# A change to a kernel

A Trainium2 kernel in Tile for eight cores. Each change is traced through the code before it is run; then its result is given, and at the end why.

## The reference

~~~python
import jax, jax.numpy as jnp
from jax import lax
import numpy as np
D_MODEL = 1024
BATCH = 1
SEQ = 2048
DEPTH = 1
HEAD_DIM = 64
N_HEADS = D_MODEL // HEAD_DIM
N_HEADS_A = N_HEADS // 2
N_KV_A = N_HEADS_A // 4
N_HEADS_B = N_HEADS - N_HEADS_A
N_KV_B = N_HEADS_B // 4
D_FF = 4 * D_MODEL
GRID_W = 64
BLOCK = 128
WINDOW = 128
N_BUCKETS = 32
MAX_DISTANCE = 128
ROPE_THETA = 10000.0
EPS = 1e-6
NEG_INF = -1e30
IN_WIDTHS = (N_HEADS_A * HEAD_DIM, N_KV_A * HEAD_DIM, N_KV_A * HEAD_DIM,
             N_HEADS_B * HEAD_DIM, N_KV_B * HEAD_DIM, N_KV_B * HEAD_DIM)
IN_TOTAL = sum(IN_WIDTHS)
kernel_name = "hybrid_axial_global_window_sink_encoder"
def rmsnorm(x, g):
    xf = x.astype(jnp.float32)
    y = xf * lax.rsqrt(jnp.mean(xf * xf, axis=-1, keepdims=True) + EPS)
    return (y * g.astype(jnp.float32)).astype(x.dtype)
def _rope_half(x, ang):
    cos = jnp.cos(ang).astype(x.dtype)
    sin = jnp.sin(ang).astype(x.dtype)
    x1, x2 = jnp.split(x, 2, axis=-1)
    return jnp.concatenate([x1 * cos - x2 * sin, x2 * cos + x1 * sin], axis=-1)
def axial_rope(x, row, col):
    half = HEAD_DIM // 2
    nf = half // 2
    freqs = ROPE_THETA ** (-jnp.arange(nf, dtype=jnp.float32) / nf)
    ang_r = row.astype(jnp.float32)[:, None] * freqs[None, :]
    ang_c = col.astype(jnp.float32)[:, None] * freqs[None, :]
    return jnp.concatenate([_rope_half(x[..., :half], ang_r),
                            _rope_half(x[..., half:], ang_c)], axis=-1)
def t5_bucket(rel):
    nb = N_BUCKETS // 2
    ret = (rel > 0).astype(jnp.int32) * nb
    n = jnp.abs(rel)
    max_exact = nb // 2
    nf = jnp.maximum(n, 1).astype(jnp.float32)
    large = max_exact + (jnp.log(nf / max_exact) / np.float32(np.log(MAX_DISTANCE / max_exact))
                         * (nb - max_exact)).astype(jnp.int32)
    large = jnp.minimum(large, nb - 1)
    return ret + jnp.where(n < max_exact, n, large)
def global_axial_gqa(q, k, v, gq, gk):
    bsz, s_len = q.shape[0], q.shape[1]
    rows = s_len // GRID_W
    row = jnp.repeat(jnp.arange(rows, dtype=jnp.int32), GRID_W)
    col = jnp.tile(jnp.arange(GRID_W, dtype=jnp.int32), rows)
    q = rmsnorm(q, gq).transpose(0, 2, 1, 3)
    k = rmsnorm(k, gk).transpose(0, 2, 1, 3)
    v = v.transpose(0, 2, 1, 3)
    q = axial_rope(q, row, col)
    k = axial_rope(k, row, col)
    grp = N_HEADS_A // N_KV_A
    nblk = s_len // BLOCK
    qb = jnp.moveaxis(q.reshape(bsz, N_KV_A, grp, nblk, BLOCK, HEAD_DIM), 3, 0)
    scale = HEAD_DIM ** -0.5
    def one_block(qblk):
        s = jnp.einsum('bkgqd,bksd->bkgqs', qblk, k).astype(jnp.float32) * scale
        p = jax.nn.softmax(s, axis=-1).astype(v.dtype)
        return jnp.einsum('bkgqs,bksd->bkgqd', p, v)
    o = lax.map(one_block, qb)
    return o.transpose(1, 0, 4, 2, 3, 5).reshape(bsz, s_len, N_HEADS_A * HEAD_DIM)
def window_sink_gqa(q, k, v, sink, rel_table):
    bsz, s_len = q.shape[0], q.shape[1]
    grp = N_HEADS_B // N_KV_B
    nblk = s_len // BLOCK
    span = 3 * BLOCK
    qb = jnp.moveaxis(q.transpose(0, 2, 1, 3).reshape(bsz, N_KV_B, grp, nblk, BLOCK, HEAD_DIM), 3, 0)
    pad = ((0, 0), (0, 0), (BLOCK, BLOCK), (0, 0))
    kp = jnp.pad(k.transpose(0, 2, 1, 3), pad)
    vp = jnp.pad(v.transpose(0, 2, 1, 3), pad)
    a = jnp.arange(BLOCK, dtype=jnp.int32)
    c = jnp.arange(span, dtype=jnp.int32)
    rel = c[None, :] - BLOCK - a[:, None]
    band = jnp.abs(rel) <= WINDOW
    bias = rel_table[t5_bucket(rel)]
    bias = bias.transpose(2, 0, 1).reshape(N_KV_B, grp, BLOCK, span).astype(jnp.float32)
    sink_l = sink.reshape(N_KV_B, grp, 1).astype(jnp.float32)
    scale = HEAD_DIM ** -0.5
    def one_block(args):
        qblk, n = args
        start = n * BLOCK
        kblk = lax.dynamic_slice_in_dim(kp, start, span, axis=2)
        vblk = lax.dynamic_slice_in_dim(vp, start, span, axis=2)
        kpos = start - BLOCK + c
        valid = band & ((kpos >= 0) & (kpos < s_len))[None, :]
        s = jnp.einsum('bkgqd,bksd->bkgqs', qblk, kblk).astype(jnp.float32) * scale + bias
        s = jnp.where(valid, s, NEG_INF)
        m = jnp.maximum(jnp.max(s, axis=-1), sink_l)
        p = jnp.exp(s - m[..., None])
        denom = jnp.sum(p, axis=-1) + jnp.exp(sink_l - m)
        w = (p / denom[..., None]).astype(vblk.dtype)
        return jnp.einsum('bkgqs,bksd->bkgqd', w, vblk)
    o = lax.map(one_block, (qb, jnp.arange(nblk, dtype=jnp.int32)))
    return o.transpose(1, 0, 4, 2, 3, 5).reshape(bsz, s_len, N_HEADS_B * HEAD_DIM)
def setup_float32(seed: int = 0) -> dict:
    key = jax.random.key(0)
    ks = jax.random.split(key, 16)
    f32 = jnp.float32
    def gain(k, shape):
        return 1.0 + 0.02 * jax.random.normal(k, shape, f32)
    return {
        "x": jax.random.normal(ks[0], (BATCH, SEQ, D_MODEL), f32),
        "w_in": jax.random.normal(ks[1], (DEPTH, D_MODEL, IN_TOTAL), f32) * D_MODEL ** -0.5,
        "w_o": jax.random.normal(ks[2], (DEPTH, D_MODEL, D_MODEL), f32) * D_MODEL ** -0.5,
        "g_pre_mix": gain(ks[3], (DEPTH, D_MODEL)),
        "g_post_mix": gain(ks[4], (DEPTH, D_MODEL)),
        "q_norm_a": gain(ks[5], (DEPTH, HEAD_DIM)),
        "k_norm_a": gain(ks[6], (DEPTH, HEAD_DIM)),
        "sink_b": 0.5 * jax.random.normal(ks[7], (DEPTH, N_HEADS_B), f32),
        "rel_bias": 0.5 * jax.random.normal(ks[8], (N_BUCKETS, N_HEADS_B), f32),
        "g_pre_ffn": gain(ks[9], (DEPTH, D_MODEL)),
        "w_ffn_up": jax.random.normal(ks[10], (DEPTH, D_MODEL, D_FF), f32) * D_MODEL ** -0.5,
        "w_ffn_down": jax.random.normal(ks[11], (DEPTH, D_FF, D_MODEL), f32) * D_FF ** -0.5,
        "g_post_ffn": gain(ks[12], (DEPTH, D_MODEL)),
    }
def reference_float32(x, w_in, w_o, g_pre_mix, g_post_mix, q_norm_a, k_norm_a, sink_b, rel_bias,
              g_pre_ffn, w_ffn_up, w_ffn_down, g_post_ffn):
    bsz, s_len, _ = x.shape
    split_idx = [int(i) for i in np.cumsum(IN_WIDTHS)[:-1]]
    for l in range(DEPTH):
        h = rmsnorm(x, g_pre_mix[l])
        proj = h @ w_in[l]
        qa, ka, va, qb, kb, vb = jnp.split(proj, split_idx, axis=-1)
        qa = qa.reshape(bsz, s_len, N_HEADS_A, HEAD_DIM)
        ka = ka.reshape(bsz, s_len, N_KV_A, HEAD_DIM)
        va = va.reshape(bsz, s_len, N_KV_A, HEAD_DIM)
        qb = qb.reshape(bsz, s_len, N_HEADS_B, HEAD_DIM)
        kb = kb.reshape(bsz, s_len, N_KV_B, HEAD_DIM)
        vb = vb.reshape(bsz, s_len, N_KV_B, HEAD_DIM)
        out_a = global_axial_gqa(qa, ka, va, q_norm_a[l], k_norm_a[l])
        out_b = window_sink_gqa(qb, kb, vb, sink_b[l], rel_bias)
        mix = jnp.concatenate([out_a, out_b], axis=-1) @ w_o[l]
        x = x + rmsnorm(mix, g_post_mix[l])
        h = rmsnorm(x, g_pre_ffn[l])
        u = jax.nn.relu(h @ w_ffn_up[l])
        f = (u * u) @ w_ffn_down[l]
        x = x + rmsnorm(f, g_post_ffn[l])
    return x
_drawn_inputs = setup_float32
def setup_float32(seed=0):
    import zlib
    import numpy as np
    out = dict(_drawn_inputs(seed))
    spreads = {}
    factors = {'g_post_mix': 10.369,
     'q_norm_a': 8.0,
     'k_norm_a': 8.0,
     'sink_b': 64.0,
     'g_pre_ffn': 37.899,
     'g_post_ffn': 59.894}
    for name, (base, spread) in spreads.items():
        noise = np.random.default_rng([zlib.crc32(name.encode()), seed]).standard_normal(out[name].shape)
        drawn = base * np.exp(spread * noise) if base else spread * noise
        out[name] = __import__('jax').numpy.asarray(drawn.astype(out[name].dtype))
    for name, factor in factors.items():
        out[name] = (out[name] * factor).astype(out[name].dtype)
    return out
def setup_inputs():
    return {k: jnp.asarray(v).astype(jnp.bfloat16) for k, v in setup_float32(0).items()}
def reference(**inputs):
    out = reference_float32(**{k: v.astype(jnp.float32) for k, v in inputs.items()})
    return jax.tree.map(lambda v: v.astype(jnp.bfloat16), out)
~~~

## The kernel

This version passes the check below. Lines that stand in the diff are not repeated here, as marked.

~~~python
import numpy as np
import ml_dtypes
# ... lines 3 to 9 stand in the diff
AF = mybir.ActivationFunctionType
OP = mybir.AluOpType
AX = mybir.AxisListType
GROUPS = [list(range(8))]
EPS = 1e-6
NEG = -1e30
KSC = 256.0
WD_FREE = 2
def input_shard_spec():
    return {"x": (None, ("core_a", "core_b", "hbm"), None)}
def _rope_tables():
    freqs = 10000.0 ** (-np.arange(16, dtype=np.float64) / 16)
    s = np.arange(2048)
    ar = (s // 64)[:, None] * freqs[None, :]
    ac = (s % 64)[:, None] * freqs[None, :]
    c = np.concatenate([np.cos(ar), np.cos(ar), np.cos(ac), np.cos(ac)], 1)
    sn = np.concatenate([-np.sin(ar), np.sin(ar), -np.sin(ac), np.sin(ac)], 1)
    return np.stack([c, sn], 1).astype(np.float32)
def _bucket_onehot():
    e = np.zeros((33, 512), np.float32)
    i = np.arange(512)
    rel = i - 255
    n = np.abs(rel)
    nf = np.maximum(n, 1).astype(np.float32)
    large = 8 + (np.log(nf / np.float32(8)) / np.float32(np.log(16.0)) * 8).astype(np.int32)
    large = np.minimum(large, 15)
    b = (rel > 0) * 16 + np.where(n < 8, n, large)
    inb = n <= 128
    e[b[inb], i[inb]] = 1.0
    e[32, ~inb] = NEG
    return e.astype(ml_dtypes.bfloat16)
def _edge_masks():
    m = np.zeros((8, 128, 2), np.float32)
    m[0, :, 0] = NEG
    m[7, :, 1] = NEG
    return m
KB = 1024
def kernel(tc, ins, outs):
    nc = tc.nc
    V, A, G, T, SY = nc.vector, nc.scalar, nc.gpsimd, nc.tensor, nc.sync
    out = outs[0]
    rope_d = nc.inline_tensor(_rope_tables(), name="rope_tab")
# ... lines 52 to 58 stand in the diff
            tc.psum_pool(name="ps_t", bufs=2) as pst, \
            tc.psum_pool(name="ps_f", bufs=1) as psf, \
            tc.psum_pool(name="ps_v", bufs=1) as psv, \
            tc.sbuf_pool(name="work", bufs=2) as wk, \
            tc.sbuf_pool(name="map", bufs=1) as xp:
        cursor = [0]
        def xt(shape, dt, name, bufs=1, at=None):
            size = int(np.prod(shape[1:])) * (4 if dt == F32 else 2)
            size = (size + 31) // 32 * 32
            if at is None:
                at = cursor[0]
                cursor[0] += size * bufs
            return xp.tile(shape, dt, name=name, offset=at, bufs=bufs)
        def ftile(shape, dt=F32, name="f"):
            return psf.tile(shape, dt, name=name, tag="f")
        def stile(name="s"):
            return pss.tile([128, 2, 512], F32, name=name, tag="s")
        def ttile(shape, dt=F32, name="t"):
            return pst.tile(shape, dt, name=name, tag="st")
        A.preload_act_table_set("natural_log_exp_and_others")
        x = pp.tile([128, 2, 1024], BF, name="x")
        idh = pp.tile([128, 128], FH, name="idh")
        idb = pp.tile([128, 128], BF, name="idb")
        flip = pp.tile([128, 128], BF, name="flip")
        gpm = pp.tile([128, 1024], BF, name="gpm")
        gff = pp.tile([128, 1024], BF, name="gff")
        gpf = pp.tile([128, 1024], BF, name="gpf")
        snk = pp.tile([128, 8], BF, name="snk")
        snkp = pp.tile([128, 4, 2], F32, name="snkp")
        nsnkp = pp.tile([128, 4, 2], F32, name="nsnkp")
        eps = pp.tile([128, 1], F32, name="eps")
        x1 = [pp.tile([128, 1024], F32, name=f"x1_{t}") for t in range(2)]
        u2 = [pp.tile([128, 32, 128], BF, name=f"u2_{t}") for t in range(2)]
        h2T = [pp.tile([128, 8, 128], BF, name=f"h2T_{t}") for t in range(2)]
        evA = xt([128, 8, 772], FH, "evA")
        QA0 = [xt([128, 4, 128], FH, f"QA0_{t}") for t in range(2)]
        QA1 = [xt([128, 4, 128], FH, f"QA1_{t}") for t in range(2)]
        Qb = [xt([128, 4, 128], BF, f"Qb_{t}") for t in range(2)]
        Mx = [xt([128, 4, 128], FH, f"Mx_{t}") for t in range(2)]
        Kb = xt([128, 4, 128], BF, "Kb")
        Vb = xt([128, 4, 128], BF, "Vb")
        BT = xt([128, 8, 384], BF, "BT")
        BL = xt([128, 8, 128], BF, "BL")
        BR = xt([128, 8, 128], BF, "BR")
        att = [xt([128, 1024], BF, f"att_{t}") for t in range(2)]
        wo = xt([128, 8, 1024], BF, "wo")
        pbase = cursor[0]
        cursor[0] += 4 * KB + 3 * KB + 3 * KB
        ATT_END = cursor[0]
        def ptile(name="p"):
            return xp.tile([128, 512], BF, name=name, offset=pbase, bufs=4, tag="p")
        def petile(name="pe"):
            return xp.tile([128, 2, 384], BF, name=name, offset=pbase + 4 * KB, bufs=2, tag="pe")
# ... lines 112 to 121 stand in the diff
        rope = xt([128, 2, 2, 64], F32, "rope")
        gq = xt([128, 64], BF, "gq")
        gk = xt([128, 64], BF, "gk")
        gqs = xt([128, 64], BF, "gqs")
        gks = xt([128, 64], BF, "gks")
        edge = xt([128, 2], F32, "edge")
        oneh = xt([33, 512], BF, "oneh")
# ... lines 129 to 139 stand in the diff
        qr = xt([128, 2, 4, 2, 64], FH, "qr")
# ... lines 141 to 217 stand in the diff
        V.tensor_copy(stgB[:, 0:256], pk[:].rearrange("p t c -> p (t c)"))
        def swap_g(dst, g):
            for b in range(2):
# ... lines 221 to 259 stand in the diff
        A.copy(stgA[0:64, 0:256], pk[0:64].rearrange("p t c -> p (t c)"))
        V.tensor_copy(stgA[64:128, 256:512], pk[64:128].rearrange("p t c -> p (t c)"))
        with tc.collective(replica_groups=GROUPS, shared_outs=[evB[:], evA[:]], sems=2) as cc:
            sB, sA = cc.sems
            iB = cc.remote_dma_broadcast_einops(evB[:], stgB[:], remote_sem=sB, repeat="R p f -> S p R f")
            iA = cc.remote_dma_broadcast_einops(evA[:], stgA[:], remote_sem=sA, repeat="R p f -> S p R f")
            cc.wait_inc(sB, iB, acquire=[evB[:]])
            arrived = cc.wait_inc(sA, iA, acquire=[evA[:]])
# ... lines 268 to 301 stand in the diff
        V.tensor_copy(Vb[:, 3:4, :], evB[:, bass.ds(rgt, 1), 256:384])
        def after(inst, dep):
            tc.add_manual_dep(inst.ins, dep.ins.name,
                              mybir.DependencyInfo(mybir.DependencyClass.Sync, mybir.DependencyReason.DATA),
                              reason="bulk load behind the gather")
        after(SY.dma_start(out=wo[:], in_=ins["w_o"][0].rearrange("(k p) f -> p k f", p=128)), arrived)
        SY.dma_start(out=gpm[:], in_=ins["g_post_mix"][0].partition_broadcast(128))
        SY.dma_start(out=gff[:], in_=ins["g_pre_ffn"][0].partition_broadcast(128))
        wuv = ins["w_ffn_up"][0].rearrange("(k p) f -> p k f", p=128)
        wup = []
        for q in range(8):
            w = xt([128, 8, 512], BF, f"wup{q}", at=ATT_END + q * 8 * KB)
            after(SY.dma_start(out=w[:], in_=wuv[:, :, q * 512:(q + 1) * 512]), arrived)
            wup.append(w)
        SY.dma_start(out=gpf[:], in_=ins["g_post_ffn"][0].partition_broadcast(128))
        evA_bf = evA[:].bitcast(BF)
        def v_of(kt, s):
            c = 512 + (kt % 2) * 130 + s * 65
            return evA_bf[:, kt // 2, c:c + 65]
        def att_b(t):
            pv = psv.tile([128, 8, 64], F32, name="pvb", tag="pv")
            nm = wk.tile([128, 4, 2], F32, name="nmb")
            dn = wk.tile([128, 4, 2], F32, name="dnb")
            for g in range(4):
                sb = stile()
                for s in range(2):
                    lo = s * 64
                    T.matmul(sb[:, s, 0:384], lhsT=Qb[t][lo:lo + 64, g, :],
                             rhs=Kb[lo:lo + 64, t:t + 3, :], start=True, stop=False)
                for s in range(2):
                    h = s * 4 + g
                    if t == 0:
# ... lines 334 to 339 stand in the diff
                V.tensor_reduce(mx[:], sb[:, :, 0:384], AX.X, OP.max)
                V.scalar_tensor_tensor(out=nm[:, g, :], in0=mx[:], scalar=-1.0, in1=nsnkp[:, g, :],
                                       op0=OP.mult, op1=OP.min)
                pe = petile()
                for s in range(2):
                    A.activation(pe[:, s, :], sb[:, s, 0:384], AF.Exp, bias=nm[:, g, s:s + 1],
                                 accum_out=dn[:, g, s:s + 1])
                pt = ttile([128, 2, 3, 128], BF)
                for s in range(2):
                    for b in range(3):
                        T.transpose(pt[:, s, b, :], pe[:, s, b * 128:(b + 1) * 128], idb[:])
                pT = pTtile()
                if g % 2:
                    V.tensor_copy(pT[:], pt[:])
                else:
                    A.copy(pT[:], pt[:])
                for s in range(2):
                    for b in range(3):
                        T.matmul(pv[:, g * 2 + s, :], lhsT=pT[:, s, b, :], rhs=Vb[:, t + b, s * 64:(s + 1) * 64],
                                 start=(g == 0 and s == 0 and b == 0), stop=(g == 3 and s == 1 and b == 2),
                                 skip_group_check=True)
            es = wk.tile([128, 4, 2], F32, name="esb")
            V.tensor_tensor(es[:], snkp[:], nm[:], OP.add)
            A.activation(es[:], es[:], AF.Exp)
            V.tensor_tensor(dn[:], dn[:], es[:], OP.add)
            rec = wk.tile([128, 8], F32, name="recb")
            V.reciprocal(rec[:], dn[:].rearrange("p g s -> p (g s)"))
            V.tensor_tensor(att[t][:, 512:1024].rearrange("p (s g d) -> p g s d", s=2, d=64),
# ... lines 368 to 413 stand in the diff
                pt = ftile([128, 4, 128], BF)
                for k in range(4):
                    T.transpose(pt[:, k, :], att[t][:, (half * 4 + k) * 128:(half * 4 + k + 1) * 128], idb[:])
                V.tensor_copy(aT[:, half * 4:half * 4 + 4, :], pt[:])
            ps = stile()
            for i, k in enumerate((4, 5, 6, 7, 0, 1, 2, 3)):
                for n in range(2):
                    T.matmul(ps[:, n, :], lhsT=aT[:, k, :], rhs=wo[:, k, n * 512:(n + 1) * 512],
                             start=i == 0, stop=i == 7)
            psf_ = ps[:].rearrange("p n c -> p (n c)")
            jk = wk.tile([128, 1024], BF, name="jk", bufs=1)
            s2 = wk.tile([128, 1], F32, name="s2")
            A.activation(jk[:], psf_, AF.Square, accum_out=s2[:])
            rs = wk.tile([128, 1], F32, name="rs1")
            rstd(rs[:], s2[:], 1024)
            tmp = wk.tile([128, 1024], F32, name="tmp", bufs=1)
            V.scalar_tensor_tensor(out=tmp[:], in0=psf_, scalar=rs[:], in1=gpm[:], op0=OP.mult, op1=OP.mult)
            V.tensor_tensor(x1[t][:], tmp[:], x[:, t, :], OP.add)
            jk2 = wk.tile([128, 1024], BF, name="jk", bufs=1)
            s3 = wk.tile([128, 1], F32, name="s3")
            A.activation(jk2[:], x1[t][:], AF.Square, accum_out=s3[:])
            rs2 = wk.tile([128, 1], F32, name="rs2")
            rstd(rs2[:], s3[:], 1024)
            h2 = wk.tile([128, 1024], BF, name="h2", bufs=1)
            V.scalar_tensor_tensor(out=h2[:], in0=x1[t][:], scalar=rs2[:], in1=gff[:], op0=OP.mult, op1=OP.mult)
            pt = ftile([128, 8, 128], BF)
            for k in range(8):
                T.transpose(pt[:, k, :], h2[:, k * 128:(k + 1) * 128], idb[:])
            V.tensor_copy(h2T[t][:], pt[:])
        def ffn_up(t):
            for q in range(8):
                ps = ftile([128, 4, 128]) if (t == 0 or q % 3 == 0) else ttile([128, 4, 128])
                for f in range(4):
                    for k in range(8):
                        T.matmul(ps[:, f, :], lhsT=wup[q][:, k, f * 128:(f + 1) * 128], rhs=h2T[t][:, k, :],
                                 start=k == 0, stop=k == 7)
                r = wk.tile([128, 4, 128], BF, name="r")
                A.activation(r[:], ps[:], AF.Relu)
# ... lines 452 to 463 stand in the diff
            jk = wk.tile([128, 1024], BF, name="jk", bufs=1)
            s2 = wk.tile([128, 2], F32, name="s2t")
            for n in range(2):
                A.activation(jk[:, n * 512:(n + 1) * 512], ps[:, n, :], AF.Square, accum_out=s2[:, n:n + 1])
                V.tensor_tensor(fg[:, n, :], ps[:, n, :], gpf[:, n * 512:(n + 1) * 512], OP.mult)
            sm = wk.tile([128, 1], F32, name="sm")
            V.tensor_tensor(sm[:], s2[:, 0:1], s2[:, 1:2], OP.add)
            rs = wk.tile([128, 1], F32, name="rs1")
            rstd(rs[:], sm[:], 1024)
            o = wk.tile([128, 2, 512], BF, name="o")
            for n in range(2):
# ... lines 475 to 490 stand in the diff
        for c in range(8):
            at = ATT_END + 64 * KB + c * 8 * KB if c < WD_FREE else (c - WD_FREE) * 8 * KB
            w = xt([128, 4, 1024], BF, f"wdn{c}", at=at)
            SY.dma_start(out=w[:], in_=wdv[:, c * 4:(c + 1) * 4, :])
# ... lines 495 to 500 stand in the diff
~~~

## The check

Each version is built for the chip and then run in the instruction-level simulator with its race detector on. The run must end, and the outputs must be finite and agree with the reference within bounds. A version can fail by a data race, a semaphore race, a deadlock, NaN or inf, wrong values, a read of memory that it has not written, or a refusal by the build. The simulator fills memory that was never written with NaN and refuses most reads of bytes that still belong to an earlier tile. Tile gives a tile its slot at its first write; tiles of one tag take their slots in the order in which the code first writes them, while other ready work may be reordered; a deadlock over slots is found when the kernel is built.

## Change 1, to the kernel above

~~~diff
--- before.py
+++ after.py
@@ -3,7 +3,8 @@
 import concourse.bass as bass
 import concourse.tile as tile
 from concourse import mybir
-from concourse.kernels.custom_comms.mesh import tile_mesh_allgather_device
+from concourse.libnrt import PhysicalAddress
+from concourse.replica_groups import get_dma_mask_from_physical, logical_to_physical_core_id
 F32 = mybir.dt.float32
 BF = mybir.dt.bfloat16
 FH = mybir.dt.float16
@@ -52,7 +53,6 @@
     oneh_d = nc.inline_tensor(_bucket_onehot(), name="bucket_oh")
     edge_d = nc.inline_tensor(_edge_masks(), name="edge_mask")
     vt_d = nc.dram_tensor("vt_scratch", [8, 512], BF)
-    og_d = [nc.dram_tensor(f"og_scratch{t}", [8, 128, 1024], BF) for t in range(2)]
     pid = nc.partition_id()
     with tc.sbuf_pool(name="pers", bufs=1) as pp, \
             tc.psum_pool(name="ps_s", bufs=2) as pss, \
@@ -112,10 +112,10 @@
         def pTtile(name="pT"):
             return xp.tile([128, 2, 3, 128], BF, name=name, offset=pbase + 7 * KB, bufs=2, tag="pT")
         win = xt([128, 8, 1536], BF, "win")
-        wg = xt([128, 8, 1536], FH, "wg")
-        xT = [xt([128, 8, 128], BF, f"xT{t}") for t in range(2)]
+        xT = [xt([128, 8, 128], FH, f"xT{t}") for t in range(2)]
         g8 = xt([8, 128], BF, "g8")
         g8T = xt([128, 8], F32, "g8T")
+        dg = [xt([128, 128], FH, f"dg{t}") for t in range(2)]
         stgA = xt([128, 772], FH, "stgA")
         stgB = xt([128, 512], BF, "stgB")
         evB = xt([128, 8, 512], BF, "evB")
@@ -129,11 +129,11 @@
         taug = xt([33, 8], BF, "taug")
         vts = xt([8, 512], BF, "vts")
         warm = xt([128, 512], BF, "warm")
-        junk = xt([128, 1024], BF, "junk")
+        junk = xt([128, 2, 1024], BF, "junk")
         CQ = xt([128, 2, 64], F32, "CQ")
-        SQ = xt([128, 2, 64], F32, "SQ")
+        SQ = xt([128, 2, 8, 64], F32, "SQ")
         CK = xt([128, 2, 64], F32, "CK")
-        SK = xt([128, 2, 64], F32, "SK")
+        SK = xt([128, 2, 2, 64], F32, "SK")
         kr = xt([128, 2, 128], FH, "kr")
         kb = xt([128, 2, 128], BF, "kb")
         qbr = xt([128, 2, 4, 2, 64], BF, "qbr")
@@ -141,77 +141,73 @@
         sqf = xt([128, 2, 512], F32, "sqf")
         raf = xt([128, 2, 512], F32, "raf")
         rbf = xt([128, 2, 512], F32, "rbf")
+        sqk = xt([128, 2, 128], F32, "sqk")
+        rak = xt([128, 2, 128], F32, "rak")
+        rbk = xt([128, 2, 128], F32, "rbk")
         ss = xt([128, 2], F32, "ss")
         rx = xt([128, 2], F32, "rx")
-        rx8 = xt([128, 2], F32, "rx8")
         EARLY_END = cursor[0]
-        AQ = nc.scalar
         xin = ins["x"][0].rearrange("(t p) d -> p t d", p=128)
         wv = ins["w_in"][0].rearrange("(k p) f -> p k f", p=128)
-        SY.dma_start(out=x[:, 0, :], in_=xin[:, 0, :])
-        AQ.dma_start(out=g8[:], in_=ins["g_pre_mix"][0].rearrange("(k p) -> k p", p=128))
-        AQ.dma_start(out=taug[0:32, :], in_=ins["rel_bias"][:, :])
-        AQ.dma_start(out=oneh[:], in_=oneh_d[:, :])
-        SY.dma_start(out=x[:, 1, :], in_=xin[:, 1, :])
-        SY.dma_start(out=win[:, :, 0:256], in_=wv[:, :, 512:768])
-        SY.dma_start(out=win[:, :, 256:512], in_=wv[:, :, 1280:1536])
+        for t in range(2):
+            SY.dma_start(out=x[:, t, :], in_=xin[:, t, :])
+        SY.dma_start(out=g8[:], in_=ins["g_pre_mix"][0].rearrange("(k p) -> k p", p=128))
+        SY.dma_start(out=taug[0:32, :], in_=ins["rel_bias"][:, :])
+        SY.dma_start(out=oneh[:], in_=oneh_d[:, :])
+        for k in (0, 4):
+            SY.dma_start(out=win[:, k:k + 4, 0:256], in_=wv[:, k:k + 4, 512:768])
+            SY.dma_start(out=win[:, k:k + 4, 256:512], in_=wv[:, k:k + 4, 1280:1536])
         SY.dma_start(out=rope[:], in_=rope_d[bass.ds(pid * 256, 256), :, :].rearrange("(t p) a d -> p t a d", p=128))
         SY.dma_start(out=gk[:], in_=ins["k_norm_a"][0].partition_broadcast(128))
-        SY.dma_start(out=gq[:], in_=ins["q_norm_a"][0].partition_broadcast(128))
-        SY.dma_start(out=edge[:], in_=edge_d[bass.ds(pid, 1), :, :].rearrange("o p a -> (o p) a"))
-        SY.dma_start(out=win[:, :, 512:1024], in_=wv[:, :, 768:1280])
-        SY.dma_start(out=win[:, :, 1024:1536], in_=wv[:, :, 0:512])
-        SY.dma_start(out=snk[:], in_=ins["sink_b"][0].partition_broadcast(128))
         def make_ident(dst, base, step):
             G.memset(dst[:], 0.0)
             G.affine_select(out=dst[:], in_=dst[:], compare_op=OP.not_equal, fill=1.0,
                             base=base, pattern=[[step, 128]], channel_multiplier=1)
         V.memset(warm[:], 0.0)
+        G.memset(eps[:], EPS)
+        make_ident(idh, 0, -1)
         make_ident(idb, 0, -1)
-        make_ident(idh, 0, -1)
-        G.memset(eps[:], EPS)
-        G.memset(taug[32:33, :], 1.0)
+        G.memset(taug[:], 1.0)
         make_ident(flip, -127, 1)
         G.memset(stgA[64:128, 0:256], KSC)
         G.memset(stgA[0:64, 256:512], 0.0)
         G.memset(stgA[0:1, 256:512], KSC)
         G.memset(stgA[:, 512:772].bitcast(BF), 1.0)
-        for t in range(2):
-            G.memset(QA1[t][0:64], 0.0)
-            G.memset(Mx[t][:], 0.0)
         wps = ftile([128, 512], name="wps")
-        for i in range(12):
+        for i in range(6):
             T.matmul(wps[:], lhsT=warm[:, 0:128], rhs=warm[:], start=True, stop=True)
         def rstd(dst, ssq, n):
             A.activation(dst, ssq, AF.Ln, bias=eps[:], scale=1.0 / n)
             A.activation(dst, dst, AF.Exp, scale=-0.5)
-        for t in range(2):
-            pt = ttile([128, 8, 128], BF)
-            for k in range(8):
-                T.transpose(pt[:, k, :], x[:, t, k * 128:(k + 1) * 128], idb[:])
-            V.tensor_copy(xT[t][:], pt[:])
-            A.activation(junk[:], x[:, t, :], AF.Square, accum_out=ss[:, t:t + 1])
+        A.activation(junk[:, 0], x[:, 0, :], AF.Square, accum_out=ss[:, 0:1])
+        V.scalar_tensor_tensor(out=junk[:, 1], in0=x[:, 1, :], scalar=1.0, in1=x[:, 1, :],
+                               op0=OP.mult, op1=OP.mult, accum_out=ss[:, 1:2])
         pg = ftile([128, 8], BF, name="pg")
         T.transpose(pg[:], g8[:], idb[0:8, 0:8])
-        V.tensor_copy(g8T[:], pg[:])
-        rstd(rx[:], ss[:], 1024)
-        G.tensor_scalar_mul(rx8[:], rx[:], 0.125)
-        def scale_w(eng, c0, c1):
-            for k in range(8):
-                eng.tensor_scalar(wg[:, k, c0:c1], win[:, k, c0:c1], g8T[:, k:k + 1], None, OP.mult)
-        scale_w(V, 0, 256)
-        scale_w(V, 256, 512)
+        A.copy(g8T[:], pg[:])
+        for t in range(2):
+            rstd(rx[:, t:t + 1], ss[:, t:t + 1], 1024)
+            V.tensor_scalar(dg[t][:], idh[:], rx[:, t:t + 1], None, OP.mult)
+            for hf in range(2):
+                pt = ttile([128, 4, 128])
+                for k in range(4):
+                    kk = hf * 4 + k
+                    T.matmul(pt[:, k, :], lhsT=x[:, t, kk * 128:(kk + 1) * 128], rhs=dg[t][:], start=True, stop=True)
+                V.tensor_tensor(xT[t][:, hf * 4:hf * 4 + 4, :], pt[:],
+                                g8T[:, hf * 4:hf * 4 + 4].unsqueeze(2).to_broadcast([128, 4, 128]), OP.mult)
         def proj(c0):
             ps = stile()
-            for t in range(2):
-                for k in range(8):
-                    T.matmul(ps[:, t, :], lhsT=xT[t][:, k, :], rhs=wg[:, k, c0:c0 + 512], start=k == 0, stop=k == 7)
+            for k in range(8):
+                for t in range(2):
+                    T.matmul(ps[:, t, :], lhsT=xT[t][:, k, :], rhs=win[:, k, c0:c0 + 512], start=k == 0, stop=k == 7)
             return ps
         stA_bf = stgA[:].bitcast(BF)
         ps = proj(0)
-        for t in range(2):
-            A.activation(kb[:, t, :], ps[:, t, 256:384], AF.Copy, scale=rx[:, t:t + 1])
-            A.activation(stgB[:, 256 + t * 128:256 + (t + 1) * 128], ps[:, t, 384:512], AF.Copy, scale=rx[:, t:t + 1])
+        A.activation(sqk[:], ps[:, :, 0:128], AF.Square)
+        V.tensor_copy(kb[:], ps[:, :, 256:384])
+        A.copy(stgB[:, 256:512].rearrange("p (t c) -> p t c", t=2), ps[:, :, 384:512])
+        A.copy(stA_bf[:, 512:772].rearrange("p (t s d) -> p t s d", s=2, d=65)[:, :, :, 0:64],
+               ps[:, :, 128:256].rearrange("p t (s d) -> p t s d", d=64))
         pk = ttile([128, 2, 128], BF)
         for t in range(2):
             T.transpose(pk[:, t, :], kb[:, t, :], idb[:])
@@ -221,39 +217,23 @@
                 G.tensor_copy(dst[:].rearrange("p (a b c) -> p a b c", b=2, c=16)[:, :, b, :],
                               g[:].rearrange("p (a b c) -> p a b c", b=2, c=16)[:, :, 1 - b, :])
         swap_g(gks, gk)
-        for dst, g, a in ((CK, gk, 0), (SK, gks, 1)):
-            G.tensor_tensor(dst[:], rope[:, :, a, :], g[:].unsqueeze(1).to_broadcast([128, 2, 64]), OP.mult)
-        swap_g(gqs, gq)
-        G.tensor_scalar_mul(gq[:], gq[:], 0.125)
-        G.tensor_scalar_mul(gqs[:], gqs[:], 0.125)
-        for dst, g, a in ((CQ, gq, 0), (SQ, gqs, 1)):
-            G.tensor_tensor(dst[:], rope[:, :, a, :], g[:].unsqueeze(1).to_broadcast([128, 2, 64]), OP.mult)
-        def norm_rope(ps, t, nh, Ct, St, outv, add_eng):
-            n = nh * 64
-            sq, ra, rb = sqf[:, t, :n], raf[:, t, :n], rbf[:, t, :n]
-            A.activation(sq, ps, AF.Square, scale=rx[:, t:t + 1])
-            ms = wk.tile([128, 8], F32, name="ms")
-            V.tensor_reduce(ms[:, :nh], sq.rearrange("p (h d) -> p h d", d=64), AX.X, OP.add)
-            V.tensor_tensor(ra.rearrange("p (h d) -> p h d", d=64), ps.rearrange("p (h d) -> p h d", d=64),
-                            Ct.unsqueeze(1).to_broadcast([128, nh, 64]), OP.mult)
-            pv4 = ps.rearrange("p (h a b c) -> p h a b c", a=2, b=2, c=16)
-            rb4 = rb.rearrange("p (h a b c) -> p h a b c", a=2, b=2, c=16)
-            s4 = St.rearrange("p (a b c) -> p a b c", b=2, c=16)
-            for b in range(2):
-                for a in range(2):
-                    V.tensor_tensor(rb4[:, :, a, b, :], pv4[:, :, a, 1 - b, :],
-                                    s4[:, a, b, :].unsqueeze(1).to_broadcast([128, nh, 16]), OP.mult)
-            rs = wk.tile([128, 8], F32, name="rs")
-            rstd(rs[:, :nh], ms[:, :nh], 64)
-            V.tensor_scalar(rs[:, :nh], rs[:, :nh], rx[:, t:t + 1], None, OP.mult)
-            add_eng.tensor_tensor(ra, ra, rb, OP.add)
-            add_eng.tensor_tensor(outv, ra.rearrange("p (s g d) -> p s g d", s=2, d=64),
-                                  rs[:, :nh].rearrange("p (s g) -> p s g", s=2).unsqueeze(3)
-                                  .to_broadcast([128, 2, nh // 2, 64]), OP.mult)
-        for t in range(2):
-            norm_rope(ps[:, t, 0:128], t, 2, CK[:, t], SK[:, t], kr[:, t].rearrange("p (s g d) -> p s g d", s=2, d=64), V)
-            A.activation(stA_bf[:, 512 + t * 130:512 + (t + 1) * 130].rearrange("p (s d) -> p s d", d=65)[:, :, 0:64],
-                         ps[:, t, 128:256].rearrange("p (s d) -> p s d", d=64), AF.Copy, scale=rx[:, t:t + 1])
+        G.tensor_tensor(CK[:], rope[:, :, 0, :], gk[:].unsqueeze(1).to_broadcast([128, 2, 64]), OP.mult)
+        for h in range(2):
+            G.tensor_tensor(SK[:, :, h, :], rope[:, :, 1, :], gks[:].unsqueeze(1).to_broadcast([128, 2, 64]), OP.mult)
+        ms = wk.tile([128, 4], F32, name="msk")
+        V.tensor_reduce(ms[:], sqk[:].rearrange("p t (h d) -> p (t h) d", d=64), AX.X, OP.add)
+        rsk = wk.tile([128, 4], F32, name="rsk")
+        rstd(rsk[:], ms[:], 64)
+        kview = ps[:, :, 0:128]
+        V.tensor_tensor(rak[:].rearrange("p t (h d) -> p t h d", d=64), kview.rearrange("p t (h d) -> p t h d", d=64),
+                        CK[:].unsqueeze(2).to_broadcast([128, 2, 2, 64]), OP.mult)
+        for b in range(2):
+            V.tensor_tensor(rbk[:].rearrange("p t (g b c) -> p t g b c", b=2, c=16)[:, :, :, b, :],
+                            kview.rearrange("p t (g b c) -> p t g b c", b=2, c=16)[:, :, :, 1 - b, :],
+                            SK[:].rearrange("p t h (a b c) -> p t (h a) b c", b=2, c=16)[:, :, :, b, :], OP.mult)
+        V.tensor_tensor(rak[:], rak[:], rbk[:], OP.add)
+        V.tensor_tensor(kr[:].rearrange("p t (h d) -> p (t h) d", d=64), rak[:].rearrange("p t (h d) -> p (t h) d", d=64),
+                        rsk[:].unsqueeze(2).to_broadcast([128, 4, 64]), OP.mult)
         pk = ttile([128, 2, 128], FH)
         for t in range(2):
             T.transpose(pk[:, t, :], kr[:, t, :], idh[:])
@@ -268,34 +248,63 @@
         pvt = ftile([8, 512])
         T.matmul(pvt[:], lhsT=taug[:], rhs=oneh[:], start=True, stop=True)
         A.copy(vts[:], pvt[:])
-        AQ.dma_start(out=vt_d[:, :], in_=vts[:])
-        AQ.dma_start(out=BT[:], in_=bass.AP(vt_d, 0, [[1, 128], [512, 8], [1, 384]]))
-        G.tensor_scalar(BL[:], BT[:, :, 0:128], edge[:, 0:1], None, OP.add)
-        G.tensor_scalar(BR[:], BT[:, :, 256:384], edge[:, 1:2], None, OP.add)
+        SY.dma_start(out=vt_d[:, :], in_=vts[:])
+        SY.dma_start(out=win[:, :, 512:1024], in_=wv[:, :, 768:1280])
+        SY.dma_start(out=BT[:], in_=bass.AP(vt_d, 0, [[1, 128], [512, 8], [1, 384]]))
+        SY.dma_start(out=win[:, :, 1024:1536], in_=wv[:, :, 0:512])
+        SY.dma_start(out=gq[:], in_=ins["q_norm_a"][0].partition_broadcast(128))
+        SY.dma_start(out=edge[:], in_=edge_d[bass.ds(pid, 1), :, :].rearrange("o p a -> (o p) a"))
+        SY.dma_start(out=snk[:], in_=ins["sink_b"][0].partition_broadcast(128))
+        swap_g(gqs, gq)
+        G.tensor_scalar_mul(gq[:], gq[:], 0.125)
+        G.tensor_scalar_mul(gqs[:], gqs[:], 0.125)
+        G.tensor_tensor(CQ[:], rope[:, :, 0, :], gq[:].unsqueeze(1).to_broadcast([128, 2, 64]), OP.mult)
+        for t in range(2):
+            G.tensor_tensor(SQ[:, t], rope[:, t, 1, :].unsqueeze(1).to_broadcast([128, 8, 64]),
+                            gqs[:].unsqueeze(1).to_broadcast([128, 8, 64]), OP.mult)
         G.tensor_copy(snkp[:], snk[:].rearrange("p (s g) -> p g s", s=2))
         G.tensor_scalar_mul(nsnkp[:], snkp[:], -1.0)
-        scale_w(V, 512, 1024)
+        for t in range(2):
+            G.memset(QA1[t][0:64], 0.0)
+            G.memset(Mx[t][:], 0.0)
         ps = proj(512)
         for t in range(2):
             A.activation(qbr[:, t].rearrange("p g s d -> p s g d"),
-                         ps[:, t].rearrange("p (s g d) -> p s g d", s=2, d=64), AF.Copy, scale=rx8[:, t:t + 1])
+                         ps[:, t].rearrange("p (s g d) -> p s g d", s=2, d=64), AF.Copy, scale=0.125)
             pq = ttile([128, 4, 128], BF)
             for g in range(4):
                 T.transpose(pq[:, g, :], qbr[:, t, g].rearrange("p s d -> p (s d)"), idb[:])
             V.tensor_copy(Qb[t][:], pq[:])
-        scale_w(G, 1024, 1536)
         ps = proj(1024)
         for t in range(2):
-            norm_rope(ps[:, t, :], t, 8, CQ[:, t], SQ[:, t], qr[:, t].rearrange("p g s d -> p s g d"), (V, G)[t])
+            pst_ = ps[:, t, :]
+            A.activation(sqf[:, t], pst_, AF.Square)
+            ms = wk.tile([128, 8], F32, name="ms")
+            V.tensor_reduce(ms[:], sqf[:, t].rearrange("p (h d) -> p h d", d=64), AX.X, OP.add)
+            V.tensor_tensor(raf[:, t].rearrange("p (h d) -> p h d", d=64), pst_.rearrange("p (h d) -> p h d", d=64),
+                            CQ[:, t].unsqueeze(1).to_broadcast([128, 8, 64]), OP.mult)
+            for b in range(2):
+                V.tensor_tensor(rbf[:, t].rearrange("p (g b c) -> p g b c", b=2, c=16)[:, :, b, :],
+                                pst_.rearrange("p (g b c) -> p g b c", b=2, c=16)[:, :, 1 - b, :],
+                                SQ[:, t].rearrange("p h (a b c) -> p (h a) b c", b=2, c=16)[:, :, b, :], OP.mult)
+            rs = wk.tile([128, 8], F32, name="rs")
+            rstd(rs[:], ms[:], 64)
+            G.tensor_tensor(raf[:, t], raf[:, t], rbf[:, t], OP.add)
+            V.tensor_tensor(qr[:, t].rearrange("p g s d -> p s g d"),
+                            raf[:, t].rearrange("p (s g d) -> p s g d", s=2, d=64),
+                            rs[:].rearrange("p (s g) -> p s g", s=2).unsqueeze(3).to_broadcast([128, 2, 4, 64]),
+                            OP.mult)
             pq = ttile([128, 4, 128], FH)
             for g in range(4):
                 T.transpose(pq[:, g, :], qr[:, t, g].rearrange("p s d -> p (s d)"), idh[:])
             A.copy(QA0[t][0:64], pq[0:64])
             V.tensor_copy(QA1[t][64:128], pq[64:128])
+        V.tensor_scalar(BL[:], BT[:, :, 0:128], edge[:, 0:1], None, OP.add)
+        V.tensor_scalar(BR[:], BT[:, :, 256:384], edge[:, 1:2], None, OP.add)
         lft = (pid + 7) % 8
         rgt = (pid + 1) % 8
-        G.tensor_copy(Kb[:, 1:3, :].rearrange("p b c -> p (b c)"), stgB[:, 0:256])
-        G.tensor_copy(Vb[:, 1:3, :].rearrange("p b c -> p (b c)"), stgB[:, 256:512])
+        V.tensor_copy(Kb[:, 1:3, :].rearrange("p b c -> p (b c)"), stgB[:, 0:256])
+        V.tensor_copy(Vb[:, 1:3, :].rearrange("p b c -> p (b c)"), stgB[:, 256:512])
         V.tensor_copy(Kb[:, 0:1, :], evB[:, bass.ds(lft, 1), 128:256])
         V.tensor_copy(Vb[:, 0:1, :], evB[:, bass.ds(lft, 1), 384:512])
         V.tensor_copy(Kb[:, 3:4, :], evB[:, bass.ds(rgt, 1), 0:128])
@@ -334,6 +343,8 @@
                         T.matmul(sb[:, s, 0:128], lhsT=flip[:], rhs=BL[:, h, :], start=False, stop=False)
                         T.matmul(sb[:, s, 128:384], lhsT=flip[:], rhs=BT[:, h, 128:384], start=False, stop=True)
                     else:
+                        if t == 0:
+                            cc.wait_entry_barrier(synchronizes=[r[:] for r in recv])
                         T.matmul(sb[:, s, 0:256], lhsT=flip[:], rhs=BT[:, h, 0:256], start=False, stop=False)
                         T.matmul(sb[:, s, 256:384], lhsT=flip[:], rhs=BR[:, h, :], start=False, stop=True)
                 mx = wk.tile([128, 2], F32, name="mxb")
@@ -368,46 +379,47 @@
                             pv[:].rearrange("p (g s) d -> p g s d", s=2),
                             rec[:].rearrange("p (g s) -> p g s", s=2).unsqueeze(3).to_broadcast([128, 4, 2, 64]),
                             OP.mult)
-        def att_a(t):
-            for u in range(2):
-                gs = slice(u * 2, u * 2 + 2)
-                mxc = wk.tile([128, 2, 2, 4], F32, name="mxc")
-                for gi in range(2):
-                    g = u * 2 + gi
-                    for c in range(4):
-                        sp = stile()
-                        T.matmul(sp[:, 0, :], lhsT=QA0[t][0:64, g, :], rhs=evA[0:64, 2 * c:2 * c + 2, 0:256],
-                                 start=True, stop=True)
-                        T.matmul(sp[:, 1, :], lhsT=QA1[t][64:128, g, :], rhs=evA[64:128, 2 * c:2 * c + 2, 256:512],
-                                 start=True, stop=True)
-                        V.tensor_reduce(mxc[:, gi, :, c:c + 1], sp[:], AX.X, OP.max)
-                mx = wk.tile([128, 2, 2], F32, name="mxa")
-                V.tensor_reduce(mx[:], mxc[:], AX.X, OP.max)
-                V.tensor_scalar(Mx[t][:, gs, 64:65], mx[:, :, 0:1], -1.0 / KSC, None, OP.mult)
-                V.tensor_scalar(Mx[t][:, gs, 0:1], mx[:, :, 1:2], -1.0 / KSC, None, OP.mult)
-                pr = ftile([128, 2, 128])
-                for gi in range(2):
-                    T.matmul(pr[:, gi, :], lhsT=Mx[t][:, u * 2 + gi, :], rhs=idh[:], start=True, stop=True)
-                A.copy(QA0[t][64:65, gs, :], pr[64:65])
-                A.copy(QA1[t][0:1, gs, :], pr[0:1])
-                pv = psv.tile([128, 4, 65], F32, name="pva", tag="pv")
-                for kt in range(16):
-                    st = ttile([128, 512])
-                    r, b = kt // 2, (kt % 2) * 128
-                    T.matmul(st[:, 0:256], lhsT=evA[0:65, r, b:b + 128], rhs=QA0[t][0:65, gs, :],
+        def a_max(t, u):
+            gs = slice(u * 2, u * 2 + 2)
+            mxc = wk.tile([128, 2, 2, 4], F32, name="mxc")
+            for gi in range(2):
+                g = u * 2 + gi
+                for c in range(4):
+                    sp = stile()
+                    T.matmul(sp[:, 0, :], lhsT=QA0[t][0:64, g, :], rhs=evA[0:64, 2 * c:2 * c + 2, 0:256],
                              start=True, stop=True)
-                    T.matmul(st[:, 256:512], lhsT=evA[:, r, 256 + b:384 + b], rhs=QA1[t][:, gs, :],
+                    T.matmul(sp[:, 1, :], lhsT=QA1[t][64:128, g, :], rhs=evA[64:128, 2 * c:2 * c + 2, 256:512],
                              start=True, stop=True)
-                    p = ptile()
-                    A.activation(p[:], st[:], AF.Exp)
-                    for j in range(4):
-                        T.matmul(pv[:, j, :], lhsT=p[:, j * 128:(j + 1) * 128], rhs=v_of(kt, j // 2),
-                                 start=(kt == 0 and j == 0), stop=(kt == 15 and j == 3), skip_group_check=True)
-                rec = wk.tile([128, 2, 2], F32, name="reca")
-                V.reciprocal(rec[:], pv[:].rearrange("p (s g) d -> p s g d", s=2)[:, :, :, 64])
-                V.tensor_tensor(att[t][:, 0:512].rearrange("p (s g d) -> p s g d", s=2, d=64)[:, :, gs, :],
-                                pv[:].rearrange("p (s g) d -> p s g d", s=2)[:, :, :, 0:64],
-                                rec[:].unsqueeze(3).to_broadcast([128, 2, 2, 64]), OP.mult)
+                    V.tensor_reduce(mxc[:, gi, :, c:c + 1], sp[:], AX.X, OP.max)
+            mx = wk.tile([128, 2, 2], F32, name="mxa")
+            V.tensor_reduce(mx[:], mxc[:], AX.X, OP.max)
+            V.tensor_scalar(Mx[t][:, gs, 64:65], mx[:, :, 0:1], -1.0 / KSC, None, OP.mult)
+            V.tensor_scalar(Mx[t][:, gs, 0:1], mx[:, :, 1:2], -1.0 / KSC, None, OP.mult)
+            pr = ftile([128, 2, 128])
+            for gi in range(2):
+                T.matmul(pr[:, gi, :], lhsT=Mx[t][:, u * 2 + gi, :], rhs=idh[:], start=True, stop=True)
+            A.copy(QA0[t][64:65, gs, :], pr[64:65])
+            A.copy(QA1[t][0:1, gs, :], pr[0:1])
+        def a_soft(t, u):
+            gs = slice(u * 2, u * 2 + 2)
+            pv = psv.tile([128, 4, 65], F32, name="pva", tag="pv")
+            for kt in range(16):
+                st = ttile([128, 512])
+                r, b = kt // 2, (kt % 2) * 128
+                T.matmul(st[:, 0:256], lhsT=evA[0:65, r, b:b + 128], rhs=QA0[t][0:65, gs, :],
+                         start=True, stop=True)
+                T.matmul(st[:, 256:512], lhsT=evA[:, r, 256 + b:384 + b], rhs=QA1[t][:, gs, :],
+                         start=True, stop=True)
+                p = ptile()
+                A.activation(p[:], st[:], AF.Exp)
+                for j in range(4):
+                    T.matmul(pv[:, j, :], lhsT=p[:, j * 128:(j + 1) * 128], rhs=v_of(kt, j // 2),
+                             start=(kt == 0 and j == 0), stop=(kt == 15 and j == 3), skip_group_check=True)
+            rec = wk.tile([128, 2, 2], F32, name="reca")
+            V.reciprocal(rec[:], pv[:].rearrange("p (s g) d -> p s g d", s=2)[:, :, :, 64])
+            V.tensor_tensor(att[t][:, 0:512].rearrange("p (s g d) -> p s g d", s=2, d=64)[:, :, gs, :],
+                            pv[:].rearrange("p (s g) d -> p s g d", s=2)[:, :, :, 0:64],
+                            rec[:].unsqueeze(3).to_broadcast([128, 2, 2, 64]), OP.mult)
         def mix_out(t):
             aT = wk.tile([128, 8, 128], BF, name="aT", bufs=1)
             for half in (1, 0):
@@ -452,12 +464,11 @@
                 V.tensor_tensor(u2[t][:, q * 4:(q + 1) * 4, :], r[:], r[:], OP.mult)
         def ffn_down(t):
             ps = stile()
-            for n in range(2):
-                for c in range(8):
-                    for f in range(4):
-                        ff = c * 4 + f
-                        T.matmul(ps[:, n, :], lhsT=u2[t][:, ff, :], rhs=wdn[c][:, f, n * 512:(n + 1) * 512],
-                                 start=ff == 0, stop=ff == 31)
+            order = [(n, ff) for ff in range(32) for n in range(2)] if t == 0 else \
+                    [(n, ff) for n in range(2) for ff in range(32)]
+            for n, ff in order:
+                T.matmul(ps[:, n, :], lhsT=u2[t][:, ff, :], rhs=wdn[ff // 4][:, ff % 4, n * 512:(n + 1) * 512],
+                         start=ff == 0, stop=ff == 31)
             return ps
         def tail(t, ps):
             fg = wk.tile([128, 2, 512], F32, name="tmp", bufs=1)
@@ -475,16 +486,18 @@
                 V.scalar_tensor_tensor(out=o[:, n, :], in0=fg[:, n, :], scalar=rs[:],
                                        in1=x1[t][:, n * 512:(n + 1) * 512], op0=OP.mult, op1=OP.add)
             return o
-        def send(t, o):
-            tile_mesh_allgather_device(tc, og_d[t][:, :, :], o[:].rearrange("p n c -> p (n c)"),
-                                       "R p f -> S R p f", replica_groups=GROUPS)
-            SY.dma_start(out=out[0].rearrange("(r t p) d -> t r p d", t=2, p=128)[t], in_=og_d[t][:, :, :])
         wdv = ins["w_ffn_down"][0].rearrange("(f p) d -> p f d", p=128)
         att_b(0)
+        a_max(0, 0)
         att_b(1)
-        att_a(0)
+        a_max(0, 1)
+        a_soft(0, 0)
+        a_max(1, 0)
+        a_soft(0, 1)
         mix_out(0)
-        att_a(1)
+        a_max(1, 1)
+        a_soft(1, 0)
+        a_soft(1, 1)
         mix_out(1)
         ffn_up(0)
         wdn = []
@@ -495,6 +508,27 @@
             wdn.append(w)
         o0 = tail(0, ffn_down(0))
         ffn_up(1)
-        send(0, o0)
         o1 = tail(1, ffn_down(1))
-        send(1, o1)
+        recv = [xt([128, 8, 1024], BF, f"recv{t}", at=ATT_END + t * 16 * KB) for t in range(2)]
+        ov = out[0].rearrange("(r t p) d -> t p r d", t=2, p=128)
+        with tc.collective(replica_groups=GROUPS, shared_outs=[r[:] for r in recv], sems=2) as cc:
+            for t, o in enumerate((o0, o1)):
+                of = o[:].rearrange("p n c -> p (n c)")
+                for arm in tc.SwitchCoreId([mybir.EngineType.Pool]):
+                    rank = arm.logical % 8
+                    root = logical_to_physical_core_id(arm.logical - rank, arm.node_id_4)
+                    if rank:
+                        pa = PhysicalAddress.from_phys(root)
+                        cc.remote_dma(recv[t][:, rank, :], of, remote_sem=cc.sems[t], pid=pa.pnc,
+                                      routing_id=pa.rid,
+                                      dma_engine_mask=get_dma_mask_from_physical(arm.pa.phys, root))
+                    else:
+                        if t == 0:
+                            cc.wait_entry_barrier(synchronizes=[r[:] for r in recv])
+                        total = sum(bin(get_dma_mask_from_physical(
+                            logical_to_physical_core_id(arm.logical + r, arm.node_id_4), root)).count("1")
+                            for r in range(1, 8))
+                        cc.wait_inc(cc.sems[t], total, acquire=[recv[t][:]])
+                with tc.If(pid == 0):
+                    SY.dma_start(out=ov[t][:, 0, :], in_=of)
+                    SY.dma_start(out=ov[t][:, 1:8, :], in_=recv[t][:, 1:8, :])
~~~

### Trace

1. Hunks, in order.
 - Imports: `tile_mesh_allgather_device` goes; `PhysicalAddress` and the mask helpers come.
 - `og_d` DRAM scratch goes.
 - Map tiles: `wg` goes; `xT` becomes fp16; `dg` is added; `junk`, `SQ`, `SK` grow; `sqk`, `rak`, `rbk` are added; `rx8` goes.
 - Loads: all on `SY`, `win` split by k; later columns, `gq`, `edge`, `snk` move after the K/V gather.
 - Fills: `G.memset(taug[:], 1.0)` replaces `G.memset(taug[32:33, :], 1.0)`; `QA1`/`Mx` fills move later.
 - Norm: x is transposed by a matmul against `dg`, gain folded into `xT`; `proj` reads `win`.
 - K, Q: `norm_rope` is written out.
 - `att_b`: a `wait_entry_barrier` in the `else` branch.
 - `att_a` is split into `a_max` and `a_soft`, interleaved.
 - `ffn_down`: matmul order. The end: a gather to rank 0 in `recv`, output under `tc.If(pid == 0)`.

2. Map space. `wg` frees 8*1536*2 = 24576 bytes per partition. Added: `dg` 512, `junk` 2048, `SQ` 3584, `SK` 512, `sqk`/`rak`/`rbk` 3072. The early region shrinks. `recv` takes ATT_END to ATT_END+32 KB, within the old `wup0`..`wup3`. No overflow arises.

3. New transposition: `pt[:, k, :]` = x[:, 128 columns].T @ `dg[t]`. Output element (d, p) is x[p, d]*rx[p]. The evacuation multiplies by `g8T[d]` through `hf * 4:hf * 4 + 4`; k=0, hf=0 takes column 0, and k=3, hf=1 takes column 7. So `xT` is the normalised, gained x, and `proj` needs no later `rx`. Each product is a closed one-matmul group with its own columns of one bank. Does `idh` exist first? `make_ident(idh, 0, -1)` precedes it. `eps` is filled before `rstd`. Both halves of `ss` have a writer: ScalarE for 0, VectorE's accumulator for 1. This closes.

4. K path. `sqk` is [128,2,128]; the `p (t h) d` view gives four rows, matching `ms` [128,4]. `rbk` for b=0 takes the b=1 part of K with `SK`'s b=0 part, which holds -sin times the swapped gain; b=1 takes b=0 with +sin. That is the rope formula. Each VectorE instruction has one PSUM input (`kview`) and one SBUF input, which suits the Trainium skill's PSUM page, where a second PSUM input would read as zeros. V goes to columns 0..63 of each 65, leaving the ones. Closed.

5. Q path. `SQ[:, t]` is [128,8,64], viewed as (h a)=16 groups, and `pst_` has 512/32=16 groups. The GpSimd add touches only `raf` and `rbf`, both SBUF. `scale=0.125` replaces `rx8` because rx is already in `xT`. `QA1[t][0:64]` is zeroed before `a_max` writes row 0. Closed.

6. The `taug` writes. In the loads: `SY.dma_start(out=taug[0:32, :], in_=ins["rel_bias"][:, :])`. Later in the same code: `G.memset(taug[:], 1.0)`. The old fill touched row 32 only, so rows 0..31 kept the table. Does the new one overlap? `taug` is [33, 8]; the memset covers rows 0..32. The two are write-after-write on rows 0..31, and dependencies follow the order in which the code writes them, so the memset waits for the DMA's completion and lands second. No later line printed reloads `taug`. Every row therefore holds 1.0.

7. Following it: `T.matmul(pvt[:], lhsT=taug[:], rhs=oneh[:])` gives, at offset i in band, one hot row times 1.0 = 1.0; out of band, NEG*1.0. For i=255 (rel 0) the bias should be rel_bias[0, h], and for i=300 another bucket's value; both come out 1.0 for all eight heads. `vts`, `vt_d`, `BT`, `BL`, `BR` carry a flat 1.0 in the band. The values are finite, and no race results because Tile orders the writes.

8. Size. rel_bias has standard deviation 0.5, so window weights shift by tens of per cent between buckets. A flat 1.0 cancels in the softmax except against the sink, which gets no such bias. Heads with strongly positive sinks give nearly zero output; the others average V over the band with wrong weights. The A half is sharply peaked and larger, so the error in `mix` is roughly a few per cent. It then passes the post-mix gain near 10 and the FFN's gains near 38 and 60. The bound is not printed.

9. `att_b`'s new barrier: `if t == 0: cc.wait_entry_barrier(...)` sits in the `else` of `if t == 0`. For t=0 the first branch runs; for t=1 the inner test is false. It is never emitted, and `recv`, defined later, is never looked up there. Harmless.

10. Attention interleaving. `pv` has one slot: `pvb`(0), `pvb`(1), then four `pva`, each read out before the next first write. `a_max(0,1)` writes `QA0[0][64:65, 2:4]`, while `a_soft(0,0)` reads groups 0:2. `pss` has 2 slots of 2 banks, `pst` 2, `psf` 1, `psv` 1: eight banks. No cycle shows. In `ffn_down(0)`, alternating n alternates banks, each with its own `start` at ff=0, so no group clears the other's bits.

11. Final gather. `recv` overlays `wup0`..`wup3`, last read in `ffn_up(1)`. Might a peer write before rank 0 has finished? `shared_outs` lists both tiles, and the root waits with `wait_entry_barrier`; the first collective likewise sends with no printed explicit wait. How `cc.remote_dma` honours entry is not printed; this stays a risk. Senders r=1..7 each use the mask from their core to root; `total` sums the same masks' bits. Two semaphores separate t=0 and t=1. Row 0 comes from `of`, rows 1..7 from `recv`; slot 0 of `recv` is never read. `o` has 2 buffers, so both outputs survive. Only rank 0 stores; whether other cores' outputs are inspected is not printed.

12. Weighing. The `taug` overwrite is certain on every schedule and erases an input. The entry ordering of `recv` and the store from one core are only possible troubles. The forecast is finite but wrong output, with doubt only about how tight the bounds are against a few per cent.

Verdict before the run: it gives wrong values (chance of passing: 23 in 100).

### Result

The version gave wrong values.

~~~text
AssertionError: relative error 4.284766e-02 > 2e-2
assert 0.042847662750293426 < 0.02
~~~

## Trying a fix

Steps 6 to 8 found it: `G.memset(taug[:], 1.0)` overwrites the loaded table, and the message's 4.284766e-02 against 2e-2 is step 8's few per cent. The fill must reach row 32 only, so the loads keep their new order.

~~~diff
--- before.py
+++ after.py
@@ -168,5 +168,5 @@
         make_ident(idh, 0, -1)
         make_ident(idb, 0, -1)
-        G.memset(taug[:], 1.0)
+        G.memset(taug[32:33, :], 1.0)
         make_ident(flip, -127, 1)
         G.memset(stgA[64:128, 0:256], KSC)
~~~

Rows 0 to 31 keep `rel_bias` and row 32 holds the 1.0 that multiplies NEG, so the in-band biases are right again. The fill writes no row that the DMA writes, and no space or count changes. What remains is a second source of error hidden under 0.0428, or fp16 rounding in `dg` and `xT`, enlarged by the large gains. The checked paths of steps 3 to 5 and 10 make that unlikely. Chance of passing: 90 in 100.

The patched version passed the check.

The run confirms that narrowing the fill brings the outputs within the bound (the patched version was not run on a chip). The patch cures the fault: rows 0 to 31 keep the loaded table. It gives up only the whole-tile form of the fill; the new load order and the rest of the change stay. Moving the full memset ahead of the `rel_bias` load would be another place to mend, which no run tested.

## Why change 1 failed

The rule that decides the case is that overlapping writes keep the order in which the code has them; it comes from Tile's tracking of write-after-write. Before the change the load and the fill of `taug` had no row in common, so their order did not matter. A chip would be harmed too: the ordered overwrite is part of the program itself (not run on a chip).

The trace in hindsight. The forecast was right. Step 6 decided it, by setting the whole-tile fill against the earlier load, and step 7 carried the 1.0 through to `BT`. Step 8's "roughly a few per cent" was a guess about `mix`; the message measures the output, against a bound that the trace had not seen.

Step 2's sizes hold on a recount: two [128, 128] fp16 tiles take 2 * 256 = 512 bytes, `SQ` grows from 512 to 4096, and the two 16 KB `recv` tiles cover the four 8 KB tiles `wup0`..`wup3`. Two sentences of the trace are too wide, without effect on the verdict. Step 4's "Each VectorE instruction has one PSUM input" holds only for the three multiplies that read `kview`; the reduction, the add and the last multiply read SBUF alone. Step 7's flat 1.0 in `BL` and `BR` leaves out core 0 and core 7, where `edge` adds `NEG` to one of them.

Step 11's doubts about entry ordering and the store from one core are settled as far as the check goes: the patched version keeps those lines and passes.

To carry over. When a change widens a fill from one row to a whole tile, look for an earlier load into the other rows: Tile keeps the two writes in code order, so the fill silently replaces the loaded data.
